# A change to a kernel

A Trainium2 kernel in raw Bass. Each change is traced through the code before it is run; then its result is given, and at the end why.

## The inputs

From the reference program:

~~~python
D_MODEL = 1024
BATCH = 1
SEQ = 256
DEPTH = 2
CHUNK = 64
N_A_LAYERS = DEPTH // 2
N_B_LAYERS = DEPTH - N_A_LAYERS
HEAD_DIM = 64
N_HEADS_A = D_MODEL // HEAD_DIM
N_HEADS_B = D_MODEL // HEAD_DIM
N_KV_HEADS_B = 4
GROUP_B = N_HEADS_B // N_KV_HEADS_B
WINDOW = 128
WINDOW_CHUNKS = WINDOW // CHUNK
Q_BLOCK = 128
D_FF = 2816
RMS_EPS = 1e-6
MACARON_WEIGHT = 0.5
N_NORMS = 6
kernel_name = "yoco_fox_swa_sink_macaron"
_drawn_inputs = setup_inputs
def setup_inputs(seed: int = 0) -> dict:
    key = jax.random.key(seed)
    ks = jax.random.split(key, 16)
    D, F = D_MODEL, D_FF
    hd_a = N_HEADS_A * HEAD_DIM
    hd_b = N_HEADS_B * HEAD_DIM
    kv_b = N_KV_HEADS_B * HEAD_DIM
    nrm = lambda k, shape, fan_in: jax.random.normal(k, shape, jnp.float32) * fan_in ** -0.5
    return {
        "x": jax.random.normal(ks[0], (BATCH, SEQ, D), jnp.float32),
        "ffn_w_gate": nrm(ks[1], (DEPTH, 2, D, F), D),
        "ffn_w_up": nrm(ks[2], (DEPTH, 2, D, F), D),
        "ffn_w_down": nrm(ks[3], (DEPTH, 2, F, D), F),
        "norm_g": 1.0 + 0.05 * jax.random.normal(ks[4], (DEPTH, N_NORMS, D), jnp.float32),
        "a_w_in": nrm(ks[5], (N_A_LAYERS, D, 3 * hd_a + N_HEADS_A), D),
        "a_b_f": jax.random.uniform(ks[6], (N_A_LAYERS, N_HEADS_A), jnp.float32, 1.0, 6.0),
        "a_w_o": nrm(ks[7], (N_A_LAYERS, hd_a, D), hd_a),
        "kv_norm_g": 1.0 + 0.05 * jax.random.normal(ks[8], (D,), jnp.float32),
        "b_w_kv": nrm(ks[9], (D, 2 * kv_b), D),
        "b_w_q": nrm(ks[10], (N_B_LAYERS, D, hd_b), D),
        "b_sinks": 0.5 * jax.random.normal(ks[11], (N_B_LAYERS, N_HEADS_B), jnp.float32),
        "b_w_o": nrm(ks[12], (N_B_LAYERS, hd_b, D), hd_b),
    }
def setup_inputs(seed=0):
    import zlib
    import numpy as np
    out = dict(_drawn_inputs(seed))
    spreads = {}
    factors = {}
    for name, (base, spread) in spreads.items():
        noise = np.random.default_rng([zlib.crc32(name.encode()), seed]).standard_normal(out[name].shape)
        drawn = base * np.exp(spread * noise) if base else spread * noise
        out[name] = __import__('jax').numpy.asarray(drawn.astype(out[name].dtype))
    for name, factor in factors.items():
        out[name] = (out[name] * factor).astype(out[name].dtype)
    return out
~~~

## The kernel

This version passes the check below. Parts that the changes do not touch are left out, as marked.

~~~python
from contextlib import ExitStack
import numpy as np
import concourse.bass as bass
from concourse import mybir
F32 = mybir.dt.float32
F32R = mybir.dt.float32r
ALU = mybir.AluOpType
ACT = mybir.ActivationFunctionType
AX = mybir.AxisListType
P = 128
NB = 2
D = 1024
DC = D // P
# ... lines 14 to 16 left out
DH = 64
H = D // DH
PAIRS = H // 2
KVH = 4
COLS = 512
RING = 3
DMAS = 2
EPS = 1e-6
SEG = 3 * P
MASKED = -1.0e38
FAR = 1.0e38
GAINS = 3
GU = (0, 1)
HT = 2
Y = 4
SC = (0, 1)
# ... lines 33 to 38 stand in the diff
    ident = np.eye(P)
    tri = k <= s
    diag = np.where(s <= k, 0.0, MASKED)
    causal = np.concatenate([diag, np.zeros((P, P)), diag], 1)
    q0, q1, keys = k, k + P, np.arange(2 * P)[None, :]
    def band(q, key):
        near = (key // 64 <= q // 64) & (key // 64 >= q // 64 - 1)
        return np.where(near, np.abs(q - key), FAR)
    dist = np.concatenate([band(q0, keys[:, :P]), band(q1, keys)], 1)
    return np.concatenate([ident, tri, np.ones((P, P)), causal, dist], 1).astype(np.float32)
def trunk(nc, x_in, w_gate, w_up, w_down, norm_g, a_w_in, a_b_f, a_w_o, kv_norm_g, b_w_kv, b_w_q,
          b_sinks, b_w_o, tables, out):
    ctx = ExitStack()
    with ctx:
# ... lines 53 to 56 left out
        w_raw = sb("w_raw", [P, RING, 4, COLS])
        w_hi = sb("w_hi", [P, RING, 4, COLS], F32R)
        w_lo = sb("w_lo", [P, RING, 4, COLS], F32R)
# ... lines 60 to 63 left out
        xt_hi = sb("xt_hi", [P, 2, DC, NB * P], F32R)
        xt_lo = sb("xt_lo", [P, 2, DC, NB * P], F32R)
        ht_hi = sb("ht_hi", [P, 2, NB * P], F32R)
        ht_lo = sb("ht_lo", [P, 2, NB * P], F32R)
        zeros = sb("zeros", [P, COLS], F32R)
        rows = sb("rows", [P, NB, COLS])
        silu = rows[:, 0, :].rearrange("p (t f) -> p t f", t=NB)
        hid = rows[:, 1, :].rearrange("p (t f) -> p t f", t=NB)
        v_rows = sb("v_rows", [P, NB, D])
        q_t = sb("q_t", [P, PAIRS, NB * P])
        k_t = sb("k_t", [P, PAIRS, NB * P])
# ... lines 75 to 103 left out
        ps = ctx.enter_context(nc.psum_tensor("ps", [P, 8, 512], F32))
        raw_landed = [sem(f"raw_landed{i}") for i in range(RING)]
        hi_ready, lo_ready, unit_used = sem("hi_ready"), sem("lo_ready"), sem("unit_used")
# ... lines 107 to 117 left out
        ht_hi_ready, ht_ready, y0_ready = sem("ht_hi_ready"), sem("ht_ready"), sem("y0_ready")
        f_raw, f_rows_ready, f_t_raw, fz_ready, fe_ready = (sem("f_raw"), sem("f_rows_ready"), sem("f_t_raw"),
                                                            sem("fz_ready"), sem("fe_ready"))
# ... lines 121 to 123 left out
        cb_raw, decay_ready, sc_raw, logits_done = (sem("cb_raw"), sem("decay_ready"), sem("sc_raw"),
                                                    sem("logits_done"))
        neg_mx_ready, exp_ready, probs_ready = sem("neg_mx_ready"), sem("exp_ready"), sem("probs_ready")
        pt_raw, pt_ready, ot_raw, ot_hi_ready, ot_ready = (sem("pt_raw"), sem("pt_ready"), sem("ot_raw"),
                                                           sem("ot_hi_ready"), sem("ot_ready"))
        N_FFN, N_FOX, N_KV, N_SWA = 3 * STEPS, 16, 2, 8
        U_FFN0 = 0
        U_FOX = U_FFN0 + N_FFN
        U_FFN1 = U_FOX + N_FOX
# ... lines 133 to 137 left out
        QK = [0, 4, 6, 10]
        V = [2, 8]
        F_OUT, S_OUT = 12, 4
        ROW_ORDER = ["qk0", "v0", "qk1", "qk2", "v1", "qk3", "kv", "q0", "q1"]
        TURN_ORDER = ["qk0", "qk1", "qk2", "qk3", "kv", "q0", "q1"]
        FFN_PREP = [0, 2, 4, 6]
        P_FOX, P_KV, P_SWA = 1, 3, 5
        VERSION = [0, 1, 2, 3, 3, 4, 5]
        GAIN_ROWS = [(0, 0), (0, 1), (0, 2), (0, 3), (0, 4), (0, 5), None, (1, 0), (1, 1), (1, 2), (1, 3), (1, 4),
                     (1, 5)]
        PRE = [0, 2, 4, 6, 7, 9, 11]
        POST = [1, 3, 5, 8, 10, 12]
        SUBLAYERS = len(POST)
# ... lines 151 to 156 stand in the diff
        @block.sync
        def _(sp):
            def load_gain(m):
                before = m - GAINS
                if before >= 0 and before in PRE:
                    sp.wait_ge(xg_ready, QS * (PRE.index(before) + 1))
                elif before >= 0:
                    sp.wait_ge(x_ready, NB * (POST.index(before) + 1))
                row = GAIN_ROWS[m]
                src = kv_norm_g if row is None else norm_g[row[0], row[1]]
                sp.dma_start(gains[:, m % GAINS, :], src.partition_broadcast(P)).then_inc(gain_landed[m % GAINS], 16)
            def load(u, pieces, i=0):
                if u >= RING or looped(i):
                    sp.wait_ge(lo_ready, u - RING + 1 + 3 * i)
                for dst, src in pieces:
                    sp.dma_start(dst, src).then_inc(raw_landed[u % RING], 16)
            def columns(u, w, cols, half):
                width = COLS // len(cols)
                load(u, [(w_raw[:, u % RING, :, n * width:(n + 1) * width],
                          w[half * 4 * P:(half + 1) * 4 * P, col:col + width].rearrange("(k p) n -> p k n", p=P))
                         for n, col in enumerate(cols)])
# ... lines 178 to 186 left out
            def ffn(f, next_gains):
# ... lines 188 to 190 left out
                gate_up(u + 2, l, j, 0, 1)
                gate_up(u + 3, l, j, 1, 1)
                down(u + 4, l, j, 0)
                for m in next_gains:
                    load_gain(m)
                with sp.Fori(1, STEPS - 1) as i:
                    gate_up(u + 2, l, j, 0, i + 1, i)
                    gate_up(u + 3, l, j, 1, i + 1, i)
                    down(u + 4, l, j, i, i)
# ... lines 200 to 206 stand in the diff
                    load_gain(0)
            ffn(0, [1, 2])
            fox_units = sorted([(QK[g], [g * 2 * P, D + g * 2 * P]) for g in range(4)]
                               + [(V[g], [2 * D + g * COLS, 2 * D + g * COLS + COLS // 2]) for g in range(2)])
            for u, cols in fox_units:
                for half in range(2):
                    columns(U_FOX + u + half, a_w_in[0], cols, half)
                if u == V[0]:
                    load_gain(3)
                    load_gain(4)
            output_projection(U_FOX + F_OUT, a_w_o[0])
            ffn(1, [5, 6, 7])
            for half in range(2):
                columns(U_KV + half, b_w_kv, [0, COLS // 2], half)
            ffn(2, [8, 9])
            for n in range(4):
                columns(U_SWA + n, b_w_q[0], [(n // 2) * COLS, (n // 2) * COLS + COLS // 2], n % 2)
            load_gain(10)
            load_gain(11)
            output_projection(U_SWA + S_OUT, b_w_o[0])
# ... lines 227 to 258 left out
        def _(act):
            act.dma_start(table[:, :], tables).then_inc(table_landed, 16)
            def split(u, i=0):
                act.wait_ge(raw_landed[u % RING], DMAS * 16 * (u // RING + 1) + DMAS * 16 * i)
                if u >= RING or looped(i):
                    act.wait_ge(unit_used, u - RING + 1 + 3 * i)
                nc.scalar.activation(w_hi[:, u % RING], w_raw[:, u % RING], ACT.Copy).then_inc(hi_ready, 1)
# ... lines 266 to 280 left out
            def xt_parts(k, t):
                for half in range(2):
                    n = 2 * t + half
                    act.wait_ge(xt_raw, QS * k + n + 1)
                    nc.scalar.activation(xt_hi[:, k % 2, 4 * half:4 * half + 4, t * P:(t + 1) * P],
                                         ps[:, n, :].rearrange("p (c t) -> p c t", t=P),
                                         ACT.Copy).then_inc(xt_hi_ready, 1)
            def boundary(b, last_unit, k):
                act.wait_ge(y0_ready, b + 1)
                square(ps[:, Y:Y + 2, :], ss_y[:, 0:1], sq_y_ready, NB * b + 1)
                if k is not None:
                    split(last_unit + 2)
                act.wait_ge(unit_used, last_unit + 1)
                square(ps[:, Y + 2:Y + 4, :], ss_y[:, 1:2], sq_y_ready, NB * b + 2)
# ... lines 295 to 298 left out
            def silu_step(f, u, n, i=0, first=False):
                for t in range(NB):
                    if t == 0:
                        act.wait_ge(gu0_ready, n + 1 + i)
                    else:
                        act.wait_ge(unit_used, u + 1 + 3 * i)
# ... lines 305 to 310 left out
            def ht_part(n, i=0):
                act.wait_ge(ht_raw, n + 1 + i)
                nc.scalar.activation(ht_hi[:, :, :], ps[:, HT, :].rearrange("p (c t) -> p c t", c=2),
                                     ACT.Copy).then_inc(ht_hi_ready, 1)
# ... lines 315 to 332 left out
            def rows_out(last_unit, dst, bank=ROWS[0]):
                act.wait_ge(unit_used, last_unit + 1)
                act.wait_ge(r_x_ready, NB * VERSION[P_FOX if last_unit < U_FFN1 else P_SWA] + NB)
                nc.scalar.activation(dst, ps[:, bank, :], ACT.Copy, scale=r_x[:, 0:1]).then_inc(rows_act, 1)
            def heads_out(name, dst, scale):
                act.wait_ge(rows_t, made(TURN_ORDER, name))
                nc.scalar.activation(dst, ps[:, ROWS[0], :].rearrange("p (c t) -> p c t", c=2), ACT.Copy,
                                     scale=scale).then_inc(heads_act, 1)
            def exps(pair):
                b, s, windowed = pair % 2, pair % 3, pair >= PAIRS
                act.wait_ge(neg_mx_ready, pair + 1)
                for j in range(2):
                    for t, cols in enumerate((slice(0, P), slice(P, SEG))):
                        last = nc.scalar.activation(probs[:, s, j, cols], probs[:, s, j, cols], ACT.Exp,
                                                    bias=neg_mx[:, b, j, t:t + 1], accum_out=sums[:, b, j, t:t + 1])
                if windowed:
                    last = nc.scalar.activation(sink_e[:, b], sink_d[:, b], ACT.Exp)
                last.then_inc(exp_ready, 1)
            def probs_t_out(pair):
                act.wait_ge(pt_raw, pair + 1)
                if pair >= 2:
                    act.wait_ge(ot_raw, pair - 1)
                for j in range(2):
                    last = nc.scalar.activation(probs_t[:, pair % 2, j, :], ps[:, PTB[j], 0:SEG], ACT.Copy)
# ... lines 357 to 364 stand in the diff
            xt_parts(0, 1)
            square_x(0)
            act.dma_start(wf_raw[:, :, :], a_w_in[0, :, 3 * D:3 * D + H].rearrange("(k p) h -> p k h", p=P))\
               .then_inc(small_landed, 16)
            act.dma_start(bf[:, :], a_b_f[0].partition_broadcast(P)).then_inc(small_landed, 16)
            act.dma_start(sinks[:, :], b_sinks[0].partition_broadcast(P)).then_inc(small_landed, 16)
            ffn(0)
            U = U_FOX
            act.wait_ge(small_landed, 48)
            act.wait_ge(zeros_ready, 3)
# ... lines 375 to 442 stand in the diff
            split(U_FFN2)
            act.wait_ge(unit_used, U_KV + 2)
            act.wait_ge(r_x_ready, NB * VERSION[P_KV] + NB)
            for twin in range(2):
                nc.scalar.activation(rows[:, 0, :].rearrange("p (h s d) -> p h s d", s=2, d=DH)[:, :, twin, :],
                                     ps[:, ROWS[0], 0:KVH * DH].rearrange("p (h d) -> p h d", d=DH), ACT.Copy,
                                     scale=r_x[:, 0:1])
            nc.scalar.activation(v_rows[:, 0, 0:KVH * DH], ps[:, ROWS[0], KVH * DH:COLS], ACT.Copy,
                                 scale=r_x[:, 0:1]).then_inc(rows_act, 1)
            split(U_FFN2 + 1)
            xt_parts(4, 0)
            xt_parts(4, 1)
            heads_out("kv", k_t[:, 0:2, :], 1.0)
            ffn(2)
            U = U_SWA
# ... lines 458 to 479 stand in the diff
            boundary(5, U_FFN3 + N_FFN - 1, None)
        @block.vector
        def _(dve):
            steps = [0]
            def chained(ins):
                steps[0] += 1
                ins.then_inc(dve_step, 1)
                dve.wait_ge(dve_step, steps[0])
            def split(u, i=0):
                dve.wait_ge(hi_ready, u + 1 + 3 * i)
                nc.vector.tensor_tensor(w_lo[:, u % RING], w_raw[:, u % RING], w_hi[:, u % RING].bitcast(F32),
                                        ALU.subtract).then_inc(lo_ready, 1)
            def gain(m, half):
                dve.wait_ge(gain_landed[m % GAINS], 16 * (m // GAINS + 1))
                return gains[:, m % GAINS, half * COLS:(half + 1) * COLS]
            def pregain(k, t, half):
                cols = slice(half * COLS, (half + 1) * COLS)
                nc.vector.tensor_tensor(xg[:, t, cols], x[:, t, cols], gain(PRE[k], half), ALU.mult)\
                  .then_inc(xg_ready, 1)
            def post(b, k, t):
                dve.wait_ge(r_y_ready, NB * b + t + 1)
                for half in range(2):
                    cols = slice(half * COLS, (half + 1) * COLS)
                    chained(nc.vector.scalar_tensor_tensor(
                        out=xg[:, t, cols], in0=ps[:, Y + 2 * t + half, :], scalar=r_y[:, t:t + 1],
# ... lines 505 to 513 left out
            def xt_parts(k, t):
                for half in range(2):
# ... lines 516 to 518 left out
                    nc.vector.tensor_tensor(xt_lo[cols], ps[:, n, :].rearrange("p (c t) -> p c t", t=P),
                                            xt_hi[cols].bitcast(F32), ALU.subtract).then_inc(xt_ready, 1)
# ... lines 521 to 556 left out
            def rows_out(last_unit, dst, bank=ROWS[1]):
                dve.wait_ge(unit_used, last_unit + 1)
                dve.wait_ge(r_x_ready, NB * VERSION[P_FOX if last_unit < U_FFN1 else P_SWA] + NB)
                nc.vector.tensor_scalar(dst, ps[:, bank, :], r_x[:, 1:2], None, ALU.mult).then_inc(rows_dve, 1)
            def heads_out(name, dst, scale):
                dve.wait_ge(rows_t, made(TURN_ORDER, name))
                nc.vector.tensor_scalar(dst, ps[:, ROWS[1], :].rearrange("p (c t) -> p c t", c=2), scale, None,
                                        ALU.mult).then_inc(heads_dve, 1)
            def logits(pair):
                p, b, s, windowed = pair % PAIRS, pair % 2, pair % 3, pair >= PAIRS
                if not windowed:
                    dve.wait_ge(cb_raw, p + 1)
                    spread = ps[:, CB, :].rearrange("p (h s) -> p h s", h=2)
# ... lines 570 to 574 left out
                    last.then_inc(decay_ready, 1)
                    dve.wait_ge(decay_ready, p + 1)
# ... lines 577 to 579 left out
                for j in range(2):
                    h = 2 * p + j
                    if windowed:
                        slope = float(np.float32(2.0) ** np.float32(-8.0 * (h + 1) / H))
                        last = nc.vector.scalar_tensor_tensor(out=probs[:, s, j, :], in0=dist, scalar=-slope,
                                                              in1=ps[:, SC[j], 0:SEG], op0=ALU.mult, op1=ALU.add)
                    else:
                        for t, cols in enumerate((slice(0, P), slice(P, SEG))):
                            last = nc.vector.scalar_tensor_tensor(
                                out=probs[:, s, j, cols], in0=ps[:, SC[j], cols], scalar=c_tok[:, t, h:h + 1],
                                in1=decay[:, j, cols], op0=ALU.add, op1=ALU.add)
                last.then_inc(logits_done, 1)
                dve.wait_ge(logits_done, pair + 1)
# ... lines 593 to 599 left out
            def normalise(pair):
                b, s = pair % 2, pair % 3
                dve.wait_ge(exp_ready, pair + 1)
                if pair >= PAIRS:
                    chained(nc.vector.tensor_tensor(sums[:, b], sums[:, b], sink_e[:, b], ALU.add))
                chained(nc.vector.reciprocal(recip[:, b], sums[:, b]))
                for j in range(2):
                    for t, cols in enumerate((slice(0, P), slice(P, SEG))):
                        last = nc.vector.tensor_scalar(probs[:, s, j, cols], probs[:, s, j, cols],
                                                       recip[:, b, j, t:t + 1], None, ALU.mult)
# ... lines 610 to 617 stand in the diff
                    pregain(0, t, half)
                split(t)
                xt_parts(0, t)
            ffn(0)
            U = U_FOX
            dve.wait_ge(wf_hi_ready, 1)
            nc.vector.tensor_tensor(wf_lo[:, :, 0:H], wf_raw[:, :, :], wf_hi[:, :, 0:H].bitcast(F32),
# ... lines 625 to 631 stand in the diff
                last = nc.vector.scalar_tensor_tensor(out=fz[:, 0, t, :], in0=f_tok[:, t, :], scalar=r_x[:, t:t + 1],
                                                      in1=bf[:, :], op0=ALU.mult, op1=ALU.add)
            chained(last)
# ... lines 635 to 694 stand in the diff
            split(U_FFN2)
            for t in range(NB):
                dve.wait_ge(xt_raw, QS * P_KV + 2 * t + 2)
                for half in range(2):
                    pregain(4, t, half)
            dve.wait_ge(unit_used, U_KV + 2)
            dve.wait_ge(r_x_ready, NB * VERSION[P_KV] + NB)
            for twin in range(2):
                nc.vector.tensor_scalar(rows[:, 1, :].rearrange("p (h s d) -> p h s d", s=2, d=DH)[:, :, twin, :],
                                        ps[:, ROWS[1], 0:KVH * DH].rearrange("p (h d) -> p h d", d=DH), r_x[:, 1:2],
                                        None, ALU.mult)
            nc.vector.tensor_scalar(v_rows[:, 1, 0:KVH * DH], ps[:, ROWS[1], KVH * DH:COLS], r_x[:, 1:2], None,
                                    ALU.mult).then_inc(rows_dve, 1)
            split(U_FFN2 + 1)
            xt_parts(4, 0)
            xt_parts(4, 1)
            heads_out("kv", k_t[:, 2:4, :], 1.0)
            ffn(2)
            U = U_SWA
# ... lines 714 to 735 stand in the diff
            post(5, None, 0)
            post(5, None, 1)
        @block.tensor
        def _(pe):
            def transpose_x(k, t):
                for half in range(2):
                    pe.wait_ge(xg_ready, QS * k + 2 * t + half + 1)
                    for c in range(4):
# ... lines 744 to 752 stand in the diff
                    nc.tensor.matmul(ps[:, bank, :], xt_hi[left], w_lo[:, slot, k, :], start=False, stop=False)
                    last = nc.tensor.matmul(ps[:, bank, :], xt_lo[left], w_hi[:, slot, k, :], start=False, stop=stop)
                return last
            def unit(u, parity, half, banks, block0_done=None, i=0):
                pe.wait_ge(lo_ready, u + 1 + 3 * i)
                last = half_unit(u, 0, parity, half, banks[0])
                if block0_done is not None:
                    last.then_inc(block0_done, 1)
                half_unit(u, 1, parity, half, banks[1]).then_inc(unit_used, 1)
            def first_units(k, u, parity, banks, block0_done=None):
                for t in range(NB):
                    transpose_x(k, t)
                    for half in range(2):
                        pe.wait_ge(xt_ready, QS * k + 2 * t + half + 1)
                        pe.wait_ge(lo_ready, u + half + 1)
                        last = half_unit(u + half, t, parity, half, banks[t])
                        if t == 1:
                            last.then_inc(unit_used, 1)
                    if t == 0 and block0_done is not None:
                        last.then_inc(block0_done, 1)
            def clear_y():
                for bank in range(Y, Y + 4):
                    nc.tensor.matmul(ps[:, bank, :], zeros[:, 0:P], zeros[:, :], start=True, stop=False,
# ... lines 776 to 783 left out
            def down_part(u, t, c, stop=False):
                slot, tokens = u % RING, slice(t * P, (t + 1) * P)
                for left, w in ((ht_hi, w_hi), (ht_hi, w_lo), (ht_lo, w_hi)):
                    for half in range(2):
                        last = nc.tensor.matmul(ps[:, Y + 2 * t + half, :], left[:, c, tokens],
# ... lines 789 to 791 left out
            def down(u, n, i=0):
                pe.wait_ge(ht_ready, n + 1 + i)
                pe.wait_ge(lo_ready, u + 1 + 3 * i)
# ... lines 795 to 797 left out
                last.then_inc(unit_used, 1)
            def ffn(f, meanwhile=None):
# ... lines 800 to 804 left out
                with pe.Fori(0, STEPS - 2) as i:
                    transpose_h(n, i)
                    unit(u + 2, 0, 0, GU, i=i)
                    unit(u + 3, 0, 1, GU, block0_done=gu0_ready, i=i)
# ... lines 809 to 811 left out
                unit(u + 29, 0, 0, GU)
                unit(u + 30, 0, 1, GU, block0_done=gu0_ready)
                pe.wait_ge(ht_ready, n + 1)
                pe.wait_ge(lo_ready, u + 32)
                ht_free = [down_part(u + 31, 0, 0), down_part(u + 31, 0, 1), down_part(u + 31, 1, 0),
                           down_part(u + 31, 1, 1)]
                ht_free[-1].then_inc(unit_used, 1)
                transpose_h(n + 1)
                pe.wait_ge(ht_ready, n + 2)
                pe.wait_ge(lo_ready, u + 33)
                down_part(u + 32, 0, 0)
                down_part(u + 32, 0, 1, stop=True).then_inc(y0_ready, 1)
                down_part(u + 32, 1, 0)
                down_part(u + 32, 1, 1, stop=True).then_inc(unit_used, 1)
            def project(u, banks=ROWS, halves=(0, 1)):
                for half in halves:
                    unit(u + half, 1, half, banks)
            def rows_done(name):
                pe.wait_ge(rows_act, made(ROW_ORDER, name))
                pe.wait_ge(rows_dve, made(ROW_ORDER, name))
            def heads_done(name):
                pe.wait_ge(heads_act, made(TURN_ORDER, name))
                pe.wait_ge(heads_dve, made(TURN_ORDER, name))
            def turn(name):
                rows_done(name)
                for c in range(4):
                    for t in range(NB):
                        at = ((c % 2) * 2 + t) * P
                        last = nc.tensor.transpose(ps[:, ROWS[c // 2], at:at + P], rows[:, t, c * P:(c + 1) * P],
                                                   ident)
                last.then_inc(rows_t, 1)
            def forget_gates():
                pe.wait_ge(wf_ready, 1)
                for c in range(DC):
                    for left, right in ((wf_hi, xt_hi), (wf_hi, xt_lo), (wf_lo, xt_hi)):
                        last = nc.tensor.matmul(ps[:, 0, 0:NB * P], left[:, c, :], right[:, P_FOX % 2, c, :],
                                                start=c == 0 and left is wf_hi and right is xt_hi,
# ... lines 849 to 864 left out
            def scores(pair):
                p, windowed = pair % PAIRS, pair >= PAIRS
                if not windowed:
                    if p:
                        pe.wait_ge(decay_ready, p)
                    for j in range(2):
                        h = 2 * p + j
                        last = nc.tensor.matmul(ps[:, CB, j * NB * P:(j + 1) * NB * P],
                                                ident[0:H, h:h + 1].to_broadcast([H, P]), c_t[:, :], start=True,
                                                stop=True)
                    last.then_inc(cb_raw, 1)
                if pair:
                    pe.wait_ge(logits_done, pair)
                for j in range(2):
                    heads = slice(j * DH, (j + 1) * DH)
                    keys = k_t[heads, p // 2 if windowed else p, :]
                    nc.tensor.matmul(ps[:, SC[j], 0:P], q_t[heads, p, 0:P], keys[:, 0:P], start=True, stop=True)
                    last = nc.tensor.matmul(ps[:, SC[j], P:SEG], q_t[heads, p, P:NB * P], keys, start=True, stop=True)
                last.then_inc(sc_raw, 1)
            def transpose_probs(pair):
                pe.wait_ge(probs_ready, pair + 1)
                if pair:
                    pe.wait_ge(pt_ready, pair)
                for j in range(2):
                    for n in range(3):
                        last = nc.tensor.transpose(ps[:, PTB[j], n * P:(n + 1) * P],
                                                   probs[:, pair % 3, j, n * P:(n + 1) * P], ident)
                last.then_inc(pt_raw, 1)
            def values(pair):
                p = pair % PAIRS
# ... lines 895 to 973 stand in the diff
                turn("kv")
                heads_done("kv")
# ... lines 976 to 998 stand in the diff
_OUTS = [((1, NB * P, D), "float32")]
def kernel(**inputs):
    import numpy as _np
    import concourse.bacc as _bacc
    from concourse import mybir as _mybir
    from concourse.bass_utils import run_bass_kernel_spmd as _run
    nc = _bacc.Bacc("TRN2", target_bir_lowering=False, num_devices=1)
    arrays, args = {}, []
# ... lines 1007 to 1016 left out
~~~

## The check

Each version is built for the chip and then run in the instruction-level simulator with its race detector on. The run must end, and the outputs must be finite and agree with the reference within bounds. A version can fail by a data race, a semaphore race, a deadlock, NaN or inf, wrong values, a read of memory that it has not written, or a refusal by the build. The simulator fills memory that was never written with NaN and refuses most reads of bytes that still belong to an earlier tile.

## Change 1, to the kernel above

~~~diff
--- before.py
+++ after.py
@@ -33,6 +33,8 @@
 PTB = (2, 3)
 OT = 4
 CB = 6
+V0_BANKS = (2, 3)
+Q1_BANKS = (6, 7)
 ROWS = (5, 7)
 def constants():
     k, s = np.arange(P)[:, None], np.arange(P)[None, :]
@@ -151,6 +153,9 @@
         QS = 2 * NB
         def made(order, name):
             return order.index(name) + 1
+        def ot_bank(pair):
+            last = pair % PAIRS - (PAIRS - 2)
+            return OT if last < 0 else SC[last]
         def looped(i):
             return not isinstance(i, int)
         block = ctx.enter_context(nc.Block())
@@ -200,7 +205,8 @@
                 down(u + 32, l, j, STEPS - 1)
             def output_projection(u, w):
                 for n in range(4):
-                    columns(u + n, w, [COLS * (1 - n // 2), COLS * (1 - n // 2) + COLS // 2], n % 2)
+                    col = COLS * (1 - n % 2)
+                    columns(u + n, w, [col, col + COLS // 2], n // 2)
             for t in range(NB):
                 sp.dma_start(x[:, t, :], x_in[0, t * P:(t + 1) * P, :]).then_inc(x_landed[t], 16)
                 if t == 0:
@@ -357,8 +363,12 @@
                 last.then_inc(pt_ready, 1)
             def ot_part(pair):
                 act.wait_ge(ot_raw, pair + 1)
-                nc.scalar.activation(xt_hi[:, 0, pair % PAIRS, :], ps[:, OT, 0:NB * P], ACT.Copy)\
+                nc.scalar.activation(xt_hi[:, 0, pair % PAIRS, :], ps[:, ot_bank(pair), 0:NB * P], ACT.Copy)\
                   .then_inc(ot_hi_ready, 1)
+            def qk_rows_out(g):
+                rows_out(U_FOX + QK[g] + 1, rows[:, 0, :])
+            def q_out(g):
+                heads_out(f"qk{g}", q_t[:, 2 * g:2 * g + 2, :], DH ** -0.5)
             split(0)
             xt_parts(0, 0)
             split(1)
@@ -375,68 +385,64 @@
             nc.scalar.activation(wf_hi[:, :, 0:H], wf_raw[:, :, :], ACT.Copy).then_inc(wf_hi_ready, 1)
             boundary(0, U - 1, P_FOX)
             split(U + 2)
-            rows_out(U + QK[0] + 1, rows[:, 0, :])
+            qk_rows_out(0)
+            split(U + 3)
             act.wait_ge(f_raw, 1)
             nc.scalar.activation(f_rows[:, :], ps[0:H, 0, 0:NB * P], ACT.Copy).then_inc(f_rows_ready, 1)
-            split(U + 3)
+            q_out(0)
+            split(U + 4)
             act.wait_ge(fz_ready, 1)
             nc.scalar.activation(fz[:, 2], fz[:, 1], ACT.Exp).then_inc(act_step, 1)
             act.wait_ge(act_step, 1)
             nc.scalar.activation(fz[:, 3], fz[:, 2], ACT.Ln, bias=1.0).then_inc(fe_ready, 1)
-            split(U + 4)
-            rows_out(U + V[0] + 1, v_rows[:, 0, 0:COLS], bank=OT)
+            split(U + 5)
             act.wait_ge(c_raw, 1)
             nc.scalar.activation(c_t[:, :], ps[0:H, 1, 0:NB * P], ACT.Copy)
             nc.scalar.activation(c_tok[:, :, :], ps[:, 1, NB * P:NB * P + NB * H].rearrange("p (t h) -> p t h", h=H),
                                  ACT.Copy).then_inc(c_ready, 1)
-            split(U + 5)
-            def qk_rows_out(g):
-                rows_out(U_FOX + QK[g] + 1, rows[:, 0, :])
-            def q_out(g):
-                heads_out(f"qk{g}", q_t[:, 2 * g:2 * g + 2, :], DH ** -0.5)
-            q_out(0)
+            rows_out(U + V[0] + 1, v_rows[:, 0, 0:COLS], bank=V0_BANKS[0])
             split(U + 6)
             exps(0)
+            probs_t_out(0)
+            exps(1)
             split(U + 7)
             qk_rows_out(1)
+            ot_part(0)
+            q_out(1)
+            probs_t_out(1)
             split(U + 8)
-            probs_t_out(0)
-            q_out(1)
-            exps(1)
-            split(U + 9)
-            ot_part(0)
-            probs_t_out(1)
             exps(2)
-            split(U + 10)
-            qk_rows_out(2)
             ot_part(1)
             probs_t_out(2)
+            exps(3)
+            split(U + 9)
+            qk_rows_out(2)
+            ot_part(2)
             q_out(2)
-            exps(3)
+            probs_t_out(3)
+            split(U + 10)
+            exps(4)
+            ot_part(3)
+            probs_t_out(4)
             split(U + 11)
             rows_out(U + V[1] + 1, v_rows[:, 0, COLS:D])
             split(U + 12)
-            ot_part(2)
-            probs_t_out(3)
-            exps(4)
+            exps(5)
+            ot_part(4)
+            probs_t_out(5)
             split(U + 13)
             qk_rows_out(3)
-            ot_part(3)
-            probs_t_out(4)
+            ot_part(5)
             q_out(3)
-            exps(5)
             split(U + 14)
-            ot_part(4)
-            probs_t_out(5)
             exps(6)
-            ot_part(5)
             exps(7)
             probs_t_out(6)
+            split(U + 15)
             ot_part(6)
             probs_t_out(7)
+            split(U + 16)
             ot_part(7)
-            split(U + 15)
-            split(U + 16)
             boundary(1, U_FFN1 - 1, 2)
             ffn(1)
             boundary(2, U_KV - 1, P_KV)
@@ -458,22 +464,24 @@
             boundary(3, U - 1, P_SWA)
             split(U + 2)
             rows_out(U + 1, rows[:, 0, :])
+            split(U + 3)
             heads_out("q0", q_t[:, 0:2, :], DH ** -0.5)
-            split(U + 3)
             split(U + 4)
             exps(PAIRS)
-            split(U + 5)
             exps(PAIRS + 1)
-            rows_out(U + 3, rows[:, 0, :])
             for pair in range(PAIRS, 2 * PAIRS):
                 probs_t_out(pair)
+                if pair == PAIRS + 1:
+                    split(U + 5)
+                    rows_out(U + 3, rows[:, 0, :], bank=Q1_BANKS[0])
+                ot_part(pair)
                 if pair + 2 < 2 * PAIRS:
                     exps(pair + 2)
-                ot_part(pair)
-                if pair == PAIRS:
+                if pair == PAIRS + 1:
                     heads_out("q1", q_t[:, 4:6, :], DH ** -0.5)
                     split(U + 6)
-            split(U + 7)
+                if pair == 2 * PAIRS - 2:
+                    split(U + 7)
             split(U + 8)
             boundary(4, U_FFN3 - 1, 6)
             ffn(3)
@@ -610,8 +618,12 @@
                 last.then_inc(probs_ready, 1)
             def ot_part(pair):
                 dve.wait_ge(ot_hi_ready, pair + 1)
-                nc.vector.tensor_tensor(xt_lo[:, 0, pair % PAIRS, :], ps[:, OT, 0:NB * P],
+                nc.vector.tensor_tensor(xt_lo[:, 0, pair % PAIRS, :], ps[:, ot_bank(pair), 0:NB * P],
                                         xt_hi[:, 0, pair % PAIRS, :].bitcast(F32), ALU.subtract).then_inc(ot_ready, 1)
+            def qk_rows_out(g):
+                rows_out(U_FOX + QK[g] + 1, rows[:, 1, :])
+            def k_out(g):
+                heads_out(f"qk{g}", k_t[:, 2 * g:2 * g + 2, :], 1.0)
             for t in range(NB):
                 dve.wait_ge(x_landed[t], 16)
                 for half in range(2):
@@ -625,7 +637,9 @@
                                     ALU.subtract).then_inc(wf_ready, 1)
             boundary(0, U - 1, P_FOX)
             split(U + 2)
-            rows_out(U + QK[0] + 1, rows[:, 1, :])
+            qk_rows_out(0)
+            split(U + 3)
+            k_out(0)
             dve.wait_ge(f_t_raw, 1)
             f_tok = ps[:, 1, 0:NB * H].rearrange("p (t h) -> p t h", h=H)
             for t in range(NB):
@@ -635,60 +649,53 @@
             chained(nc.vector.scalar_tensor_tensor(out=fz[:, 1], in0=fz[:, 0], scalar=-1.0, in1=fz[:, 0],
                                                    op0=ALU.mult, op1=ALU.min))
             nc.vector.tensor_scalar(fz[:, 0], fz[:, 0], 0.0, None, ALU.min).then_inc(fz_ready, 1)
-            dve.wait_ge(fz_ready, 1)
-            split(U + 3)
+            split(U + 4)
             dve.wait_ge(fe_ready, 1)
             nc.vector.tensor_tensor(logf[:, :, :], fz[:, 0], fz[:, 3], ALU.subtract).then_inc(logf_ready, 1)
-            split(U + 4)
-            rows_out(U + V[0] + 1, v_rows[:, 1, 0:COLS], bank=CB)
             split(U + 5)
-            def qk_rows_out(g):
-                rows_out(U_FOX + QK[g] + 1, rows[:, 1, :])
-            def k_out(g):
-                heads_out(f"qk{g}", k_t[:, 2 * g:2 * g + 2, :], 1.0)
-            k_out(0)
+            rows_out(U + V[0] + 1, v_rows[:, 1, 0:COLS], bank=V0_BANKS[1])
             split(U + 6)
             logits(0)
+            normalise(0)
+            logits(1)
             split(U + 7)
-            normalise(0)
+            normalise(1)
             qk_rows_out(1)
+            ot_part(0)
+            k_out(1)
             split(U + 8)
-            k_out(1)
-            logits(1)
-            normalise(1)
-            split(U + 9)
-            ot_part(0)
             logits(2)
-            split(U + 10)
-            qk_rows_out(2)
             normalise(2)
             ot_part(1)
+            logits(3)
+            split(U + 9)
+            normalise(3)
+            qk_rows_out(2)
+            ot_part(2)
             k_out(2)
-            logits(3)
+            split(U + 10)
+            logits(4)
+            normalise(4)
+            ot_part(3)
             split(U + 11)
-            normalise(3)
             rows_out(U + V[1] + 1, v_rows[:, 1, COLS:D])
             split(U + 12)
-            ot_part(2)
-            logits(4)
-            split(U + 13)
-            normalise(4)
-            qk_rows_out(3)
-            ot_part(3)
-            k_out(3)
             logits(5)
-            split(U + 14)
             normalise(5)
             ot_part(4)
+            split(U + 13)
+            qk_rows_out(3)
+            ot_part(5)
+            k_out(3)
             logits(6)
+            split(U + 14)
             normalise(6)
-            ot_part(5)
             logits(7)
             normalise(7)
+            split(U + 15)
             ot_part(6)
+            split(U + 16)
             ot_part(7)
-            split(U + 15)
-            split(U + 16)
             boundary(1, U_FFN1 - 1, 2)
             ffn(1)
             boundary(2, U_KV - 1, P_KV)
@@ -714,22 +721,27 @@
             boundary(3, U - 1, P_SWA)
             split(U + 2)
             rows_out(U + 1, rows[:, 1, :])
+            split(U + 3)
             heads_out("q0", q_t[:, 2:4, :], DH ** -0.5)
-            split(U + 3)
+            logits(PAIRS)
             split(U + 4)
-            logits(PAIRS)
-            split(U + 5)
+            normalise(PAIRS)
             logits(PAIRS + 1)
-            rows_out(U + 3, rows[:, 1, :])
             for pair in range(PAIRS, 2 * PAIRS):
-                normalise(pair)
+                if pair + 1 < 2 * PAIRS:
+                    normalise(pair + 1)
+                if pair == PAIRS + 1:
+                    split(U + 5)
+                    rows_out(U + 3, rows[:, 1, :], bank=Q1_BANKS[1])
                 if pair + 2 < 2 * PAIRS:
                     logits(pair + 2)
                 ot_part(pair)
-                if pair == PAIRS:
+                if pair == PAIRS + 1:
                     heads_out("q1", q_t[:, 6:8, :], DH ** -0.5)
+                if pair == PAIRS + 2:
                     split(U + 6)
-            split(U + 7)
+                if pair == 2 * PAIRS - 2:
+                    split(U + 7)
             split(U + 8)
             boundary(4, U_FFN3 - 1, 6)
             ffn(3)
@@ -744,9 +756,9 @@
                         last = nc.tensor.transpose(ps[:, 2 * t + half, c * P:(c + 1) * P],
                                                    xg[:, t, (4 * half + c) * P:(4 * half + c + 1) * P], ident)
                     last.then_inc(xt_raw, 1)
-            def half_unit(u, t, parity, half, bank):
+            def half_unit(u, t, parity, half, bank, chunks=range(4)):
                 slot = u % RING
-                for k in range(4):
+                for k in chunks:
                     left = (slice(None), parity, 4 * half + k, slice(t * P, (t + 1) * P))
                     start, stop = half == 0 and k == 0, half == 1 and k == 3
                     nc.tensor.matmul(ps[:, bank, :], xt_hi[left], w_hi[:, slot, k, :], start=start, stop=False)
@@ -895,79 +907,86 @@
                 pe.wait_ge(pt_ready, pair + 1)
                 if pair:
                     pe.wait_ge(ot_ready, pair)
+                if ot_bank(pair) != OT:
+                    pe.wait_ge(logits_done, pair - p + PAIRS)
                 for j in range(2):
                     h = (2 * p + j) // 4 if pair >= PAIRS else 2 * p + j
                     v = v_rows[:, :, h * DH:(h + 1) * DH]
-                    o = ps[j * DH:(j + 1) * DH, OT, 0:NB * P]
+                    o = ps[j * DH:(j + 1) * DH, ot_bank(pair), 0:NB * P]
                     pt = probs_t[:, pair % 2, j, :]
                     nc.tensor.matmul(o, v[:, 0, :], pt[:, 0:2 * P], start=True, stop=False)
                     last = nc.tensor.matmul(o[:, P:2 * P], v[:, 1, :], pt[:, 2 * P:SEG], start=False, stop=True)
                 last.then_inc(ot_raw, 1)
-            def output_early(u, pairs_done):
-                pe.wait_ge(ot_ready, pairs_done)
-                unit(u, 0, 0, (Y + 1, Y + 3))
+            def out_part(u, n, t, pairs_done, chunks=range(4)):
+                pe.wait_ge(lo_ready, u + n + 1)
+                pe.wait_ge(ot_ready, pairs_done + 4 * (n // 2) + chunks[-1] + 1)
+                return half_unit(u + n, t, 0, n // 2, Y + 2 * t + 1 - n % 2, chunks)
             def output_rest(u, pairs_done):
-                pe.wait_ge(ot_ready, pairs_done)
-                unit(u + 1, 0, 1, (Y + 1, Y + 3))
-                pe.wait_ge(lo_ready, u + 4)
-                for t in range(NB):
-                    for half in range(2):
-                        last = half_unit(u + 2 + half, t, 0, half, Y + 2 * t)
-                        if t == 1:
-                            last.then_inc(unit_used, 1)
-                    if t == 0:
-                        last.then_inc(y0_ready, 1)
+                out_part(u, 2, 0, pairs_done, range(3))
+                values(pairs_done + PAIRS - 1)
+                out_part(u, 3, 0, pairs_done, range(3))
+                out_part(u, 2, 0, pairs_done, range(3, 4))
+                out_part(u, 3, 0, pairs_done, range(3, 4)).then_inc(y0_ready, 1)
+                out_part(u, 2, 1, pairs_done).then_inc(unit_used, 1)
+                out_part(u, 3, 1, pairs_done).then_inc(unit_used, 1)
             pe.wait_ge(table_landed, 16)
             pe.wait_ge(zeros_ready, 3)
             ffn(0)
             U = U_FOX
             first_units(P_FOX, U + QK[0], 1, ROWS)
             forget_gates()
+            turn("qk0")
             forget_tokens()
-            project(U + V[0], banks=(OT, CB))
+            unit(U + V[0], 1, 0, V0_BANKS)
             forget_sums()
-            turn("qk0")
+            unit(U + V[0] + 1, 1, 1, V0_BANKS)
             pe.wait_ge(c_ready, 1)
-            rows_done("v0")
             heads_done("qk0")
             scores(0)
-            project(U + QK[1])
+            unit(U + QK[1], 1, 0, ROWS)
+            scores(1)
+            rows_done("v0")
             transpose_probs(0)
+            unit(U + QK[1] + 1, 1, 1, ROWS)
+            values(0)
             turn("qk1")
-            scores(1)
+            transpose_probs(1)
             heads_done("qk1")
-            project(U + QK[2], halves=(0,))
-            values(0)
-            transpose_probs(1)
             scores(2)
-            project(U + QK[2], halves=(1,))
+            unit(U + QK[2], 1, 0, ROWS)
             values(1)
+            scores(3)
             transpose_probs(2)
+            unit(U + QK[2] + 1, 1, 1, ROWS)
+            values(2)
             turn("qk2")
-            scores(3)
+            transpose_probs(3)
             heads_done("qk2")
-            project(U + V[1])
-            values(2)
-            transpose_probs(3)
             scores(4)
-            rows_done("v1")
-            project(U + QK[3])
+            unit(U + V[1], 1, 0, ROWS)
             values(3)
             transpose_probs(4)
-            turn("qk3")
+            unit(U + V[1] + 1, 1, 1, ROWS)
             scores(5)
-            heads_done("qk3")
+            rows_done("v1")
+            unit(U + QK[3], 1, 0, ROWS)
             values(4)
             transpose_probs(5)
+            unit(U + QK[3] + 1, 1, 1, ROWS)
+            values(5)
+            turn("qk3")
+            out_part(U + F_OUT, 1, 0, 0)
+            heads_done("qk3")
             scores(6)
-            output_early(U + F_OUT, 4)
-            values(5)
+            out_part(U + F_OUT, 0, 0, 0)
             scores(7)
+            out_part(U + F_OUT, 0, 1, 0).then_inc(unit_used, 1)
             transpose_probs(6)
+            pe.wait_ge(decay_ready, PAIRS)
+            out_part(U + F_OUT, 1, 1, 0).then_inc(unit_used, 1)
             values(6)
             transpose_probs(7)
-            values(7)
-            output_rest(U + F_OUT, PAIRS)
+            output_rest(U + F_OUT, 0)
             ffn(1)
             first_units(P_KV, U_KV, 1, ROWS)
             def turn_keys():
@@ -976,23 +995,35 @@
             ffn(2, meanwhile=turn_keys)
             U = U_SWA
             first_units(P_SWA, U, 1, ROWS)
+            pe.wait_ge(lo_ready, U + 3)
+            half_unit(U + 2, 0, 1, 0, Q1_BANKS[0])
             turn("q0")
             heads_done("q0")
             scores(PAIRS)
-            project(U + 2, halves=(0,))
+            half_unit(U + 2, 1, 1, 0, Q1_BANKS[1]).then_inc(unit_used, 1)
             scores(PAIRS + 1)
-            project(U + 2, halves=(1,))
+            pe.wait_ge(lo_ready, U + 4)
+            half_unit(U + 3, 0, 1, 1, Q1_BANKS[0])
             for pair in range(PAIRS, 2 * PAIRS):
-                if pair == 2 * PAIRS - 2:
-                    output_early(U + S_OUT, PAIRS + 4)
                 transpose_probs(pair)
                 if pair + 2 < 2 * PAIRS:
                     scores(pair + 2)
+                if pair == 2 * PAIRS - 3:
+                    out_part(U + S_OUT, 0, 1, PAIRS).then_inc(unit_used, 1)
+                elif pair == 2 * PAIRS - 2:
+                    out_part(U + S_OUT, 1, 1, PAIRS)
+                elif pair == 2 * PAIRS - 1:
+                    out_part(U + S_OUT, 1, 0, PAIRS).then_inc(unit_used, 1)
+                    break
                 values(pair)
                 if pair == PAIRS:
+                    half_unit(U + 3, 1, 1, 1, Q1_BANKS[1]).then_inc(unit_used, 1)
+                elif pair == PAIRS + 1:
                     turn("q1")
                     heads_done("q1")
-            output_rest(U + S_OUT, 2 * PAIRS)
+                elif pair == 2 * PAIRS - 4:
+                    out_part(U + S_OUT, 0, 0, PAIRS)
+            output_rest(U + S_OUT, PAIRS)
             ffn(3)
 _INS = ["x", "ffn_w_gate", "ffn_w_up", "ffn_w_down", "norm_g", "a_w_in", "a_b_f", "a_w_o", "kv_norm_g", "b_w_kv",
         "b_w_q", "b_sinks", "b_w_o"]
~~~

### Trace

1. Hunks in diff order.
 - Constants: new V0_BANKS (2,3), equal to PTB, and Q1_BANKS (6,7).
 - `ot_bank`: pairs 6 and 7 of each group of eight go to SC banks 0 and 1, the others to OT = 4.
 - Sync `output_projection`: column block by `n % 2`, row half by `n // 2`.
 - ACT: `ot_part` reads `ot_bank`; splits, `rows_out`, `exps`, `probs_t_out`, `ot_part` and `q_out` are reordered for FOX and SWA.
 - DVE: matching reorder; `dve.wait_ge(fz_ready, 1)` goes.
 - PE: `half_unit` takes `chunks`; `values` gets a `logits_done` wait; `out_part` replaces `output_early`; FOX and SWA sequences are rewritten over banks 0-7.

2. Does the output projection still sum the right weights? Sync loads n=0: columns 512.., rows 0-511; n=1: columns 0.., rows 0-511; n=2: columns 512.., rows 512-1023; n=3: columns 0.., rows 512-1023. `out_part` passes half `n // 2` and bank `Y + 2 * t + 1 - n % 2`. For t=0 the banks are 5, 4, 5, 4; for t=1 they are 7, 6, 7, 6. Bank 5 is column half 1, so columns and banks match. `start` holds at half 0, k 0 and `stop` at half 1, k 3. The split into `range(3)` and `range(3, 4)` keeps one start and one stop per bank.

3. Does `unit_used` still count units in order? FOX: (1,0), (0,0), (0,1)+inc, (1,1)+inc. At the first inc unit F_OUT+0 is complete, at the second unit F_OUT+1 is. SWA: (0,0) at pair 12, (0,1)+inc at 13, (1,1) at 14, (1,0)+inc at 15. `output_rest` increments after (2,1) and (3,1). All counts hold.

4. Removed wait on `fz_ready` in DVE. `logf` reads fz[:, 0], written by the instruction that increments `fz_ready`. ACT waits for `fz_ready` 1 before its Exp, and then raises `fe_ready`, on which DVE waits. The order passes through ACT and closes.

5. V0 in banks 2 and 3. The earlier contents are transposes of x; `first_units` waits on `xt_ready` up to QS*k+4 before its last part, so the readers are done. `transpose_probs(0)` overwrites the banks after `rows_done("v0")`, which covers both readers. Ordered.

6. Can the FOX start stall? PE: turn qk0 needs `rows_act` and `rows_dve` for qk0, issued on both engines before `f_raw` and `f_t_raw` are needed. `forget_tokens` follows. ACT's `q_out(0)` needs `rows_t`, given by that turn. V0 units U+2 and U+3 need lo_ready U+3 and U+4, supplied by splits ahead of any wait on c. `scores(1)` needs `decay_ready` 1 and `logits_done` 1, from logits(0), behind split(U+6), whose ACT half needs unit_used U+4, reached after unit U+3. `exps(1)` needs logits(1), which needs only scores(1). The first trips advance without a cycle.

7. Pairs 6 and 7 in SC. values(6) writes bank 0 and waits `logits_done` 6-6+8 = 8, so the last logits have left both SC banks. The same expression for pair 14 gives 14-6+8 = 16. Closed by `pe.wait_ge(logits_done, pair - p + PAIRS)`.

8. Output parts sharing a bank with live data, FOX. (0,0) is bank 5 = ROWS[0]: it follows `heads_done("qk3")`. (0,1) is bank 7 = ROWS[1]: likewise after. (1,1) is bank 6 = CB: it follows `pe.wait_ge(decay_ready, PAIRS)`. Now (1,0): bank 4+0+1-1 = 4, which is OT. Who last used OT? `values(5)`, since `ot_bank(5)` has last = 5-6 = -1 and yields 4. The PE order is `values(5)`, `turn("qk3")`, `out_part(U + F_OUT, 1, 0, 0)`, `heads_done("qk3")`. Does PE know that pair 5 has been read out of bank 4?

9. The waits between those lines:
 - `turn("qk3")` waits `rows_act` and `rows_dve` for qk3. On ACT the order is `split(U + 13)`, `qk_rows_out(3)`, `ot_part(5)`, `q_out(3)`; on DVE `split(U + 13)`, `qk_rows_out(3)`, `ot_part(5)`, `k_out(3)`. Both counts arrive before `ot_part(5)` is issued.
 - `out_part` waits `lo_ready` U+12+1+1 = U+14, that is split(U+13), again ahead of `ot_part(5)`.
 - It waits `ot_ready` 0 + 4*0 + 3 + 1 = 4. Pair 5's copy raises it to 6; `values(5)` itself had waited for only 5.
 - `heads_done("qk3")`, which would cover both `ot_part(5)` reads, stands after `out_part`.
 So the first matmul, with start=True over all 512 columns of bank 4, has nothing ordering it after ACT's read of `ps[:, 4, 0:256]` or DVE's read of it. The turn's eight transposes only delay PE; no semaphore carries the order.

10. Consequence. The Trainium skill's page on PSUM says that a TensorE write and a ScalarE or VectorE access to one bank and quadrant at once collide with an error and are not arbitrated. The overwrite may also destroy pair 5's output before DVE subtracts. Either way it is a write against unordered reads.

11. Is the SWA counterpart the same? (1,0) at pair 15 is bank 4; the last OT user is pair 13 (p=5). `values(14)` precedes it on PE and waits `ot_ready` 14, which is ot_part(13) done. Ordered there. (1,1) at pair 14 is bank 6 and (0,1) bank 7, both Q1_BANKS; q1's rows were drained before turn("q1") through `rows_done`, and bank 7, which is also ROWS[1] and is written again by that turn, is covered by `heads_done("q1")`. (0,0) at pair 12 is bank 5, after `heads_done("q1")`. These close, and leave only the FOX site open.

12. Weighing. Unit order, accumulation, the removed wait and the SC reuse close. The write of bank 4 in FOX lacks an order against both readers of pair 5 on every schedule, since the missing edge does not depend on timing. No deadlock was found ahead of it. The forecast is that the race detector reports PE against ACT or DVE on bank 4; wrong values would be a later symptom.

Verdict before the run: it fails with a data race (chance of passing: 7 in 100).

### Result

The version failed with a data race.

~~~text
PsumBankConflict: PSUM bank conflict (core 0): PE WRITE(ps) and the earlier Activation READ(ps) both use PSUM bank 4, partitions 0-31, and nothing orders them: the earlier instruction is Activation instruction #155 and engine PE is only synchronized with Activation instructions through #154.
Prior Instruction I-785 : ACT Activation wait:S[ot_raw]>=6 out=[dt.float32r@xt_hi_set+1280:[[4096, 128], [1, 256]]] in=[dt.float32@ps_set+2048:[[4096, 128], [1, 256]], 0, 1, 0] func=ActivationFunctionType.Copy  update:S[ot_hi_ready]++1
Current Instruction I-3134 :  PE Matmult wait:S[ot_ready]>=4 out=[dt.float32@ps_set+2048:[[4096, 128], [1, 512]]] in=[dt.float32r@w_hi_set+2048:[[6144, 128], [1, 512]], dt.float32r@xt_hi_set:[[4096, 128], [1, 128]]] start_tensor_calc=True stop_tensor_calc=False tile_size=(128, 128) tile_position=(0, 0) 
~~~

## Trying a fix

Step 9 of the trace found it: I-785 is `ot_part(5)` on ACT, waiting `ot_raw` 6, and I-3134 opens `out_part(U + F_OUT, 1, 0, 0)` on bank 4 with only `ot_ready` 4. PE needs `ot_ready` 6, which follows both readers.

~~~diff
--- before.py
+++ after.py
@@ -976,4 +976,5 @@
             values(5)
             turn("qk3")
+            pe.wait_ge(ot_ready, PAIRS - 2)
             out_part(U + F_OUT, 1, 0, 0)
             heads_done("qk3")
~~~

`PAIRS - 2` is 6, raised by DVE's subtract of pair 5, which itself waits for ACT's copy, so both reads of bank 4 precede the write. Neither engine needs the output part to reach `ot_part(5)`: `values(5)` and the units for `qk3` are already issued, so no cycle appears. The SWA counterpart already waits for 14. The remaining risk is a conflict that this first report hid; the printed bank and unit orders show none. Chance of passing: 88 in 100.

The patched version passed the check.

The pass confirms that `ot_ready` 6 orders the start matmul after both reads of bank 4 and the check found no second fault behind it; the patched version was not run on a chip. It cures the fault and keeps the early output part, giving up only its overlap with pair 5's copies. The forecast's SWA wait for 14 stands in `values(14)`; that `out_part` itself asks for 12. No other printed place needs mending.

## Why change 1 failed

The rule that two engines on one bank and partitions must be ordered comes from the message and the Trainium skill's PSUM page. `ot_ready` 4 covers the left operand of `out_part`, not the bank's last readers. Before the change `output_early` wrote only banks 5 and 7, and bank 4 waited in `output_rest` for `ot_ready` 8. On a chip an overlap could also give wrong reads or lose pair 5's output.

The trace in hindsight. The trace's forecast was right, and by the reported cause. Steps 8 and 9 decided it.

Step 6 is false in "which needs only scores(1)". On DVE `logits(1)` stands behind `normalise(0)`, which waits `exp_ready` 1, so it also needs `exps(0)`; no cycle follows, since `scores(1)` waits only on pair 0's logits and decay.

The step's order for `f_raw` and `f_t_raw` rests partly on left-out lines of `forget_gates` and `forget_tokens`. The patched version leaves the SWA order of step 11 as it was.

To carry over. When a matmul group is moved into a PSUM bank that another stage has used, check that the waits ahead of it on PE cover the last accesses of other engines to that bank and its partitions, as well as the operands it consumes.
